# A change to a kernel

A Trainium2 kernel in raw Bass. Each change is traced through the code before it is run; then its result is given, and at the end why.

## The inputs

From the reference program:

~~~python
D_MODEL = 1024
BATCH = 1
SEQ = 1024
DEPTH = 1
DEC_BATCH = 8
DEC_SEQ = 1
PAST_LEN = 1024
PAGE_SIZE = 128
NSA_HEADS = 8
NSA_KV_HEADS = 2
HEAD_DIM = 64
NSA_GROUP = NSA_HEADS // NSA_KV_HEADS
NSA_WIDTH = NSA_HEADS * HEAD_DIM
KV_WIDTH = NSA_KV_HEADS * HEAD_DIM
CMP_BLOCK = 32
SLC_BLOCK = 64
SLC_TOPN = 16
WINDOW = 512
QUERY_BLOCK = 128
ATTN_SCALE = HEAD_DIM ** -0.5
RET_HEADS = 8
RET_KDIM = 64
RET_VDIM = 64
RET_WIDTH = RET_HEADS * RET_VDIM
RET_CHUNK = 128
ROPE_BASE = 10000.0
REL_BUCKETS = 32
REL_MAX_DIST = 1024
EPS = 1e-6
MIX_WIDTH = NSA_WIDTH + RET_WIDTH
SPLIT_WIDTHS = (NSA_WIDTH, KV_WIDTH, KV_WIDTH, KV_WIDTH, KV_WIDTH, KV_WIDTH, KV_WIDTH,
                3 * NSA_HEADS, NSA_WIDTH, RET_HEADS * RET_KDIM, RET_HEADS * RET_KDIM, RET_WIDTH, RET_WIDTH)
IN_WIDTH = sum(SPLIT_WIDTHS)
SPLIT_POINTS = tuple(int(v) for v in np.cumsum(SPLIT_WIDTHS)[:-1])
kernel_name = 'hybrid_nsa_retention_step'
_drawn_inputs = setup_inputs
def setup_inputs(seed: int = 0) -> dict:
    key = jax.random.key(seed)
    ks = jax.random.split(key, 24)
    n_pages = PAST_LEN // PAGE_SIZE
    n_phys = (DEC_BATCH * n_pages * 5) // 4
    win_buf = min(WINDOW, PAST_LEN)
    nrm = lambda k, shape, scale: jax.random.normal(k, shape, jnp.float32) * scale
    pool = (n_phys, PAGE_SIZE, NSA_KV_HEADS, HEAD_DIM)
    flat_in = CMP_BLOCK * HEAD_DIM
    return {
        'x_prompt': nrm(ks[0], (BATCH, SEQ, D_MODEL), 1.0),
        'x_sample': nrm(ks[1], (DEC_BATCH, DEC_SEQ, D_MODEL), 1.0),
        'cache_cmp_k': nrm(ks[2], pool, 1.0),
        'cache_cmp_v': nrm(ks[3], pool, 1.0),
        'cache_slc_k': nrm(ks[4], pool, 1.0),
        'cache_slc_v': nrm(ks[5], pool, 1.0),
        'cache_win_k': nrm(ks[6], (DEC_BATCH, win_buf, NSA_KV_HEADS, HEAD_DIM), 1.0),
        'cache_win_v': nrm(ks[7], (DEC_BATCH, win_buf, NSA_KV_HEADS, HEAD_DIM), 1.0),
        'state_ret': nrm(ks[8], (DEC_BATCH, RET_HEADS, RET_KDIM, RET_VDIM), 1.0),
        'page_table': jax.random.permutation(ks[9], n_phys)[:DEC_BATCH * n_pages].reshape(DEC_BATCH, n_pages).astype(jnp.int32),
        'norm_g': 1.0 + nrm(ks[10], (D_MODEL,), 0.02),
        'w_in': nrm(ks[11], (D_MODEL, IN_WIDTH), D_MODEL ** -0.5),
        'q_norm_g': 1.0 + nrm(ks[12], (HEAD_DIM,), 0.02),
        'k_norm_g': 1.0 + nrm(ks[13], (HEAD_DIM,), 0.02),
        'cmp_pe_k': nrm(ks[14], (CMP_BLOCK, HEAD_DIM), 0.1),
        'cmp_w1_k': nrm(ks[15], (flat_in, HEAD_DIM), flat_in ** -0.5),
        'cmp_w2_k': nrm(ks[16], (HEAD_DIM, HEAD_DIM), HEAD_DIM ** -0.5),
        'cmp_pe_v': nrm(ks[17], (CMP_BLOCK, HEAD_DIM), 0.1),
        'cmp_w1_v': nrm(ks[18], (flat_in, HEAD_DIM), flat_in ** -0.5),
        'cmp_w2_v': nrm(ks[19], (HEAD_DIM, HEAD_DIM), HEAD_DIM ** -0.5),
        'rel_bias': nrm(ks[20], (REL_BUCKETS, NSA_HEADS), 0.5),
        'ret_gn_g': 1.0 + nrm(ks[21], (RET_WIDTH,), 0.02),
        'w_out': nrm(ks[22], (MIX_WIDTH, D_MODEL), MIX_WIDTH ** -0.5),
    }
def setup_inputs(seed=0):
    import zlib
    import numpy as np
    out = dict(_drawn_inputs(seed))
    spreads = {}
    factors = {'cache_slc_k': 6.616,
     'cache_slc_v': 5.36,
     'q_norm_g': 8.0,
     'k_norm_g': 2.808,
     'cmp_pe_k': 8.0,
     'cmp_pe_v': 6.726,
     'rel_bias': 2.704,
     'ret_gn_g': 7.542}
    for name, (base, spread) in spreads.items():
        noise = np.random.default_rng([zlib.crc32(name.encode()), seed]).standard_normal(out[name].shape)
        drawn = base * np.exp(spread * noise) if base else spread * noise
        out[name] = jnp.asarray(drawn.astype(out[name].dtype))
    for name, factor in factors.items():
        out[name] = (out[name] * factor).astype(out[name].dtype)
    return out
~~~

## The kernel

This version passes the check below. Parts that the changes do not touch are left out, as marked.

~~~python
import math
from contextlib import ExitStack
import numpy as np
import concourse.bass as bass
from concourse import mybir
from concourse.alu_op_type import AluOpType as ALU
ACT = mybir.ActivationFunctionType
AX = mybir.AxisListType.X
F32 = mybir.dt.float32
F32R = mybir.dt.float32r
I32 = mybir.dt.int32
P = 128
D = 1024
T = 1024
TT = T // P
NT = TT + 1
B = 8
ROWS = T + B
KT = D // P
H, HKV, G, HD = 8, 2, 4, 64
# ... lines 21 to 27 left out
C_Q, C_KV, C_WG, C_ZN, C_QR, C_KR, C_VR, C_ZR = 0, 512, 1024, 1304, 1816, 2328, 2840, 3352
GROUPS = [("qr", C_QR, 512), ("kr", C_KR, 512), ("vr", C_VR, 512), ("zr", C_ZR, 512),
          ("q", C_Q, 512), ("wg", C_WG, 280), ("kv", C_KV, 512), ("zn", C_ZN, 512)]
KIND = [g[0] for g in GROUPS]
NG = len(GROUPS)
CB = 32
NBP = T // CB
NBS = B * NBP
L_FULL, L_SLC, L_SWIN, L_SCMP = T + P, T, WIN, NBP
O_FULL, O_SLC = 0, L_FULL
L_SKEW = P * (L_FULL + 1) + T
# ... lines 39 to 43 left out
L_TABLE = O_BLK + 35 * CB
N_HOT = -(-L_TABLE // 512)
# ... lines 46 to 49 left out
def rows_of(t):
    return P if t < TT else B
def view(ap, *dims):
    return bass.AP(ap.tensor, ap.offset, [list(ap.ap[0])] + [list(d) for d in dims])
# ... lines 54 to 66 left out
class Memory:
    def __init__(self, nc, at):
        self.nc, self.at = nc, at
    def put(self, name, shape, dtype=F32):
        size = (4 * int(np.prod(shape[1:])) + 31) // 32 * 32
        tensor = self.nc.alloc_sbuf_tensor_at(name, list(shape), dtype, offset=self.at)
        self.at += size
        return tensor
class Shared:
    def __init__(self, nc):
        self.nc, self.semaphores = nc, []
    def semaphore(self, name):
        self.semaphores.append(self.nc.alloc_semaphore(name=name))
# ... lines 80 to 85 left out
def layout(nc, s):
    m = Memory(nc, 16512)
    s.ident = m.put("ident", [P, P])
# ... lines 89 to 95 left out
    s.kh = m.put("k_high", [P, 2, HKV, T], F32R)
    s.k_region = 16512 + 3 * 1024
    s.kl = m.put("k_low", [P, 2, HKV, T], F32R)
    s.v_region = m.at
    s.v = m.put("v_nat", [P, 2, TT, KVW])
    s.rq_region = m.at
    s.qs = m.put("q_stack", [P, H, T], F32R)
    m.at = s.rq_region
# ... lines 104 to 106 left out
    s.kct = m.put("kct", [P, 2, T])
# ... lines 108 to 111 left out
    s.wraw = m.put("w_raw", [P, KT, 512])
    s.wh = m.put("w_high", [P, KT, 512], F32R)
    s.wl = m.put("w_low", [P, KT, 512], F32R)
    s.st_region = m.at
# ... lines 116 to 121 stand in the diff
    s.kgain = tail.put("k_gain", [P, HD])
    s.pet = tail.put("pe_t", [P, 2, CB])
    s.raw_a = Memory(nc, s.w_region).put("raw_pages_a", [P, FIRST, PAGES, P])
    s.c_first = [nc.alloc_semaphore(name=f"c_first{u}") for u in range(FIRST)]
def stores_of(kind, t):
    if kind == "zr" or kind == "zn":
# ... lines 128 to 131 left out
def project(nc, s, io):
    m = Memory(nc, s.k_region)
    rope = m.put("rope", [P, 2, NT, HD])
    rot = m.put("rotated", [P, 2, 512])
    first = Memory(nc, m.at)
# ... lines 137 to 139 left out
    assert first.at <= s.rq_region
    XS = 4
    first.at = s.rq_region + 4 * NT * 512
# ... lines 143 to 150 left out
    qdt = Memory(nc, s.kct_region + 4096).put("qt_decayed", [P, 2, 4, P])
    ktz = m.put("kt_zeroed", [P, H, P])
    scd = m.put("scores", [P, H, P])
    kd = m.put("k_decayed", [P, 512])
# ... lines 155 to 160 stand in the diff
    kgain, pet = s.kgain, s.pet
    qd = Memory(nc, s.k_region).put("q_doubled", [P, 2, D])
# ... lines 163 to 168 stand in the diff
        c[i % 2] += stores_of(kind_of(i), i % NT)
        stored.append(c)
    with ExitStack() as ctx:
        sem = s.semaphore
# ... lines 173 to 179 stand in the diff
            sem("r_turned"), sem("r_qt"), sem("r_qdt"), sem("r_scored"), sem("r_scd"))
        r_kd, r_faded, v_copied, r_out, r_grown, r_state = (
            sem("r_kd"), sem("r_faded"), sem("v_copied"), sem("r_out"), sem("r_grown"), sem("r_state"))
        cen_ready, gn_sq, gn_mean, gn_root, gn_done = (
            sem("cen_ready"), sem("gn_squared"), sem("gn_mean"), sem("gn_root"), sem("gn_done"))
# ... lines 185 to 192 left out
        ident_ready, stat_set, sum_ready, mean_ready, root_ready = (
            sem("ident_ready"), sem("stat_set"), sem("sum_ready"), sem("mean_ready"), sem("root_ready"))
        norm_ready, turned, high_ready, low_ready = (
            sem("norm_ready"), sem("turned"), sem("high_ready"), sem("low_ready"))
        hot_in, mask_set, tab_out, tab_kept, tab_stored = sem("one_hot_in"), sem("mask_set"), sem("tab_out"), sem("tab_kept"), sem("tab_stored")
        block = ctx.enter_context(nc.Block())
        nq = rows_of
        norm_index = lambda kind, t: {"q": 0, "wg": NT, "kv": 2 * NT}[kind] + t
# ... lines 201 to 206 stand in the diff
                    sp.dma_start(s.wraw[:, k, 0:w], io["w_in"][P * k:P * k + P, c0:c0 + w]).then_inc(w_in[k], 16)
            def load_x(t):
                if t >= XS:
                    sp.wait_ge(turned, 2 * (t - XS + 1))
                src = io["xp"][P * t:P * t + P, :] if t < TT else io["xs"]
                sp.dma_start(xt[0:rows_of(t), t % XS, :], src).then_inc(x_in[t % XS], 16)
# ... lines 213 to 216 left out
            sp.wait_ge(w_in[KT - 3], 16)
# ... lines 218 to 225 left out
            sp.wait_ge(tab_kept, N_HOT)
            sp.dma_start(io["table"], tab[:]).then_inc(tab_stored, 16)
            sp.wait_ge(tab_stored, 16)
# ... lines 229 to 232 left out
            for kv, pe_dram in enumerate((io["cmp_pe_k"], io["cmp_pe_v"])):
# ... lines 234 to 238 left out
            for g in range(NG):
                if 1 <= g < NG - 1:
                    load_w(g + 1)
                for t in range(NT):
                    i, kind, slot, n = g * NT + t, KIND[g], (g * NT + t) % 2, rows_of(t)
# ... lines 244 to 251 left out
                    if kind in ("qr", "kr") and t == TT:
                        sp.wait_ge(rot_added, i + 1)
                        src = s.qr if kind == "qr" else s.kr
                        sp.dma_start(io["ret_rows"][g], src[0:B, TT, :]).then_inc(rows_in, 16)
                    if kind == "vr" and t == TT:
                        sp.wait_ge(v_copied, NT)
                        sp.dma_start(io["ret_rows"][2], vr[0:B, t % 2, :]).then_inc(rows_in, 16)
# ... lines 259 to 262 left out
                    if kind == "zr":
# ... lines 264 to 278 left out
                    if kind == "wg" and stores_of(kind, t):
                        sp.wait_ge(k_norm, norm_index(kind, t) + 1)
                        sp.wait_ge(k_copied, t + 1)
                        for j in range(2):
                            if t < TT:
                                to = (io["p_win_k"], io["p_win_v"])[j][r0 - (T - WIN):r0 - (T - WIN) + P, :]
# ... lines 285 to 287 left out
                    if kind == "kv":
                        sp.wait_ge(k_norm, norm_index(kind, t) + 1)
                        sp.wait_ge(k_copied, NT + t + 1)
                        for j, name in enumerate(("cmp_k", "cmp_v", "slc_k", "slc_v")):
                            to = io["prompt_out"][name][r0:r0 + n, :] if t < TT else io["sample_out"][name]
                            sp.dma_start(to, s.st[0:n, slot, KVW * j:KVW * j + KVW]).then_inc(st_stored[slot], 16)
            sp.wait_ge(rows_in, 48)
# ... lines 295 to 298 left out
        def _(pool):
            nc.gpsimd.memset(relx[32:33, :], MASK).then_inc(mask_set, 1)
            pool.wait_ge(mask_set, 1)
            nc.gpsimd.memset(s.ident[:], 0.0).then_inc(ident_ready, 1)
            pool.wait_ge(ident_ready, 1)
            nc.gpsimd.affine_select(out=s.ident[:], in_=s.ident[:], compare_op=ALU.not_equal, fill=1.0, base=0,
                                    pattern=[[-1, P]], channel_multiplier=1).then_inc(ident_ready, 1)
            nc.gpsimd.memset(s.gates[:], 0.0).then_inc(state_set, 1)
            nc.gpsimd.memset(s.qfull[:], 0.0).then_inc(state_set, 1)
            def x_root(t):
                n = rows_of(t)
# ... lines 310 to 319 left out
            for g in range(NG):
                for t in range(NT):
                    i, kind, n = g * NT + t, KIND[g], rows_of(t)
                    if kind in ("qr", "kr"):
# ... lines 324 to 326 left out
                        if g == 0 and t == TT:
                            pool.wait_ge(tab_stored, 16)
# ... lines 329 to 331 left out
                        nc.gpsimd.tensor_tensor(to[0:n, t, :], rot[0:n, 0, :], rot[0:n, 1, :], ALU.add).then_inc(rot_added, 1)
                    if kind == "vr":
# ... lines 334 to 354 left out
        def post_evac_kind(i):
            return kind_of(i) in ("wg", "kv", "q")
        turns_before = lambda kind, t: {"q": 2 * t, "wg": 2 * NT + t, "kv": 3 * NT + 2 * t}[kind]
        @block.scalar
        def _(act):
            own = Chain(act, a_steps)
            def split_w(g, some=range(KT)):
                w = GROUPS[g][2]
                for k in some:
                    act.wait_ge(w_in[k], 16 * (g + 1))
                    if g >= 1:
                        act.wait_ge(w_used, KT * (g - 1) + k + 1)
                    nc.scalar.activation(s.wh[:, k, 0:w], s.wraw[:, k, 0:w], ACT.Copy).then_inc(w_high, 1)
            def stage_free(i):
                if stored[i][i % 2]:
# ... lines 370 to 376 stand in the diff
                        act.wait_ge(r_grown, t - 1)
                    nc.scalar.activation(vr[0:n, t % 2, :], ps, ACT.Copy).then_inc(v_copied, 1)
                if kind in ("zr", "zn"):
                    act.wait_ge(projected, i + 1)
# ... lines 381 to 384 left out
                if kind == "wg":
                    act.wait_ge(projected, i + 1)
# ... lines 387 to 393 left out
                    nc.scalar.activation(s.gates[0:n, t, :], ps[:, 256:280], ACT.Copy).then_inc(gates_raw, 1)
                    v_to = s.v[:, 1, t, :] if t < TT else s.vnew[0:B, 1, :]
                    own.step(nc.scalar.activation(v_to, ps[:, KVW:2 * KVW], ACT.Copy))
                    nc.scalar.activation(s.st[0:n, i % 2, KVW:2 * KVW], ps[:, KVW:2 * KVW], ACT.Copy).then_inc(k_copied, 1)
                if kind == "kv":
                    act.wait_ge(projected, i + 1)
# ... lines 400 to 404 left out
                    own.step(nc.scalar.activation(v_to, ps[:, 3 * KVW:4 * KVW], ACT.Copy))
                    own.step(nc.scalar.activation(s.st[0:n, i % 2, 0:2 * KVW], ps[:, 0:2 * KVW], ACT.Copy))
                    own.sync()
                    nc.scalar.activation(s.st[0:n, i % 2, 3 * KVW:4 * KVW], ps[:, 3 * KVW:4 * KVW], ACT.Copy).then_inc(k_copied, 1)
                if kind == "q":
                    act.wait_ge(projected, i + 1)
                    if t:
                        act.wait_ge(k_mean, t)
                    else:
                        act.wait_ge(gn_mean, TT)
                        act.wait_ge(rows_in, 48)
                    nc.scalar.activation(s.sq[0:n, :], ps, ACT.Square).then_inc(k_sq, 1)
            def high(bank, to, scale=1.0):
                nc.scalar.activation(to, bank, ACT.Copy, scale=scale).then_inc(k_high, 1)
            def post(i):
                kind, t = kind_of(i), i % NT
# ... lines 421 to 440 left out
            def square(t):
                n = rows_of(t)
                act.wait_ge(x_in[t % XS], 16 * (t // XS + 1))
                if t == 0:
                    act.wait_ge(stat_set, 1)
                else:
# ... lines 447 to 452 stand in the diff
                    j = 2 * t + half
                    act.wait_ge(turned, j + 1)
                    nc.scalar.activation(s.xh[:, 4 * half:4 * half + 4, P * t:P * t + n],
                                         view(s.ps[:, 3 + j % 3, 0:1], [P, 4], [1, n]), ACT.Copy).then_inc(high_ready, 1)
            act.dma_start(relx[0:32, :], io["rel_bias"]).then_inc(hot_in, 16)
            act.dma_start(hot[:], io["c_hot"]).then_inc(hot_in, 16)
            _, c0, w0 = GROUPS[0]
            for k in range(KT):
                act.dma_start(s.wraw[:, k, 0:w0], io["w_in"][P * k:P * k + P, c0:c0 + w0]).then_inc(w_in[k], 16)
# ... lines 462 to 465 left out
            split_w(0, range(0, 4))
            square(1)
            split_w(0, range(4, KT))
            square(2)
            x_high(1)
            for g in range(NG):
                for t in range(NT):
                    i = g * NT + t
                    if g == 0 and t + 3 < NT:
# ... lines 475 to 482 stand in the diff
                            act.wait_ge(r_scored, 2 * t)
                        nc.scalar.activation(qt[:], view(s.ps[:, 3, :], [P, 4], [1, P]), ACT.Copy).then_inc(r_qt, 1)
                        for e in range(2):
                            at = slice(HD * e, HD * e + HD)
                            nc.scalar.activation(ktz[at, e:H:2, :], view(s.ps[at, 4, :], [P, 4], [1, P]), ACT.Copy).then_inc(r_qt, 1)
                    if KIND[g] == "zn" and t == 0:
# ... lines 489 to 491 left out
                    if KIND[g] == "vr" and t >= 1:
                        act.wait_ge(cen_ready, t)
# ... lines 494 to 498 left out
        def _(dve):
            own = Chain(dve, v_steps)
            def split_w(g, some=range(KT)):
                w = GROUPS[g][2]
                for k in some:
                    dve.wait_ge(w_high, KT * g + k + 1)
                    nc.vector.tensor_tensor(s.wl[:, k, 0:w], s.wraw[:, k, 0:w], f32(s.wh[:, k, 0:w]),
# ... lines 506 to 513 stand in the diff
                        dve.wait_ge(rot_added, i)
                    own.step(nc.vector.tensor_tensor(view(rot[0:n, 0, :], [HD, H], [1, HD]), view(ps, [HD, H], [1, HD]),
                                                     view(rope[0:n, 0, t, :], [0, H], [1, HD]), ALU.mult))
                    for half in range(2):
# ... lines 518 to 525 left out
                    dve.sem_inc(free, 1)
                if kind == "vr":
                    dve.wait_ge(v_copied, t + 1)
                    dve.sem_inc(free, 1)
                if kind == "zr":
# ... lines 531 to 542 left out
                    dve.sem_inc(free, 1)
                if kind == "zn":
                    dve.wait_ge(silu, NT + t + 1)
                    dve.sem_inc(free, 1)
                if kind in ("wg", "kv", "q"):
# ... lines 548 to 553 left out
                    own.step(nc.vector.tensor_reduce(s.stat[0:n, 0:heads], view(s.sq[0:n, 0:1], [HD, heads], [1, HD]), AX, ALU.add))
                    own.sync()
                    nc.vector.tensor_scalar(s.stat[0:n, 8:8 + heads], s.stat[0:n, 0:heads], 1.0 / HD, EPS,
                                            ALU.mult, ALU.add).then_inc(k_mean, 1)
# ... lines 558 to 593 left out
                    dve.sem_inc(free, 1)
            def post(i):
                kind, t = kind_of(i), i % NT
# ... lines 597 to 622 left out
            def mean(t):
                n = rows_of(t)
                dve.wait_ge(sum_ready, t + 1)
                nc.vector.tensor_scalar(s.stat[0:n, 16 + t:17 + t], s.stat[0:n, t:t + 1], 1.0 / D, EPS,
                                        ALU.mult, ALU.add).then_inc(mean_ready, 1)
            def norm(t):
                n = rows_of(t)
# ... lines 630 to 633 left out
            def x_low(t):
                n = rows_of(t)
                for half in range(2):
                    j = 2 * t + half
                    dve.wait_ge(high_ready, j + 1)
# ... lines 639 to 649 stand in the diff
            for j in range(2):
                keep_table(j)
            x_low(0)
            split_w(0, range(0, 4))
            mean(1)
            split_w(0, range(4, 6))
            norm(1)
            split_w(0, range(6, KT))
            mean(2)
            x_low(1)
            for g in range(NG):
                for t in range(NT):
                    i = g * NT + t
                    if g == 0:
# ... lines 664 to 671 left out
                            own.step(nc.vector.tensor_scalar(s.gain[:, 0:1], s.gain[:, 0:1], HD ** -0.5, None, ALU.mult))
                        if t + 2 < NT:
                            x_low(t + 2)
                        if 1 <= t < N_HOT - 1:
# ... lines 676 to 682 stand in the diff
                        if t >= 2:
                            dve.wait_ge(r_out, t - 1)
                        dve.wait_ge(r_qt, 3 * t + 1)
                        nc.vector.tensor_tensor(qdt[:, t % 2, :, :], view(s.ps[:, 3, :], [P, 4], [1, P]), qdec[:], ALU.mult).then_inc(r_qdt, 1)
                    if KIND[g] == "vr" and t >= 1:
# ... lines 688 to 690 left out
                        for e in range(2):
                            at = slice(HD * e, HD * e + HD)
                            ins = nc.vector.tensor_tensor(state[at, e:H:2, :], faded[at, e:H:2, :],
                                                          view(s.ps[at, 3, HD * e:HD * e + 1], [P, 4], [1, HD]), ALU.add)
# ... lines 695 to 697 left out
                    if KIND[g] == "vr" and t < TT:
                        for e in range(2):
                            dve.wait_ge(r_scored, 2 * t + e + 1)
                            nc.vector.tensor_tensor(scd[:, e:H:2, :], view(s.ps[:, 5 + e, :], [P, 4], [1, P]),
                                                    dec[:, e:H:2, :], ALU.mult).then_inc(r_scd, 1)
                    if KIND[g] == "vr" and t >= 1:
                        retention_norm(nc, s, dve, own, cen, P, s.ps[:, 7, :], r_out, t, gn_done, t - 1, cen_ready, gn_sq, gn_mean)
                    evac(i)
                    if i >= 1 and post_evac_kind(i - 1):
                        post(i - 1)
            own.sync()
# ... lines 709 to 734 stand in the diff
                else:
                    ins.then_inc(projected, 1)
            def turn_ret(t):
# ... lines 738 to 743 left out
                for bank, src in ((3, s.qr), (4, s.kr)):
                    for j in range(4):
                        last = nc.tensor.transpose(s.ps[:, bank, P * j:P * j + P], src[:, t, P * j:P * j + P], s.ident[:])
                last.then_inc(r_turned, 1)
            def score(t):
                pe.wait_ge(r_qt, 3 * (t + 1))
                if t >= 1:
# ... lines 751 to 756 stand in the diff
                    last.then_inc(r_scored, 1)
            def out_ret(c):
                pe.wait_ge(v_copied, c + 1)
                pe.wait_ge(r_scd, 2 * (c + 1))
                pe.wait_ge(r_qdt, c + 1)
                if c >= 1:
                    pe.wait_ge(r_state, c)
                    pe.wait_ge(cen_ready, c)
                for h in range(H):
                    out = s.ps[:, 7, HD * h:HD * h + HD]
                    nc.tensor.matmul(out, scd[:, h, :], vr[:, c % 2, HD * h:HD * h + HD], start=True, stop=False)
                    last = nc.tensor.matmul(out, qdt[:, c % 2, h // 2, :], state[:, h, :], start=False, stop=True)
                last.then_inc(r_out, 1)
            def grow(c):
# ... lines 771 to 776 left out
                for j in range(4):
                    last = nc.tensor.matmul(s.ps[:, 3, P * j:P * j + P], kd[:, P * j:P * j + P], vr[:, c % 2, P * j:P * j + P],
                                            start=True, stop=True)
                last.then_inc(r_grown, 1)
            def post(i):
                kind, t = kind_of(i), i % NT
                n = rows_of(t)
                st = s.st[0:n, i % 2, :]
                one = s.ident[0:n, 0:n]
# ... lines 786 to 819 left out
            def turn_x(t):
                n = rows_of(t)
                pe.wait_ge(norm_ready, t + 1)
                for half in range(2):
# ... lines 824 to 826 left out
                    for c in range(4):
                        k = 4 * half + c
                        last = nc.tensor.transpose(s.ps[:, 3 + j % 3, P * c:P * c + n],
                                                   xt[0:n, t % XS, P * k:P * k + P], s.ident[0:n, 0:n])
                    last.then_inc(turned, 1)
            def table(j):
                if j >= 2:
                    pe.wait_ge(tab_kept, j - 1)
                w = min(512, L_TABLE - 512 * j)
                nc.tensor.matmul(s.ps[0:H, 6 + j % 2, 0:w], relx[:], hot[:, 512 * j:512 * j + w], start=True, stop=True).then_inc(tab_out, 1)
            pe.wait_ge(ident_ready, 2)
# ... lines 838 to 842 left out
            for i in range(n_idx):
                kind, t = kind_of(i), i % NT
                if kind == "qr":
# ... lines 846 to 850 left out
                    if 1 <= t < N_HOT - 1:
# ... lines 852 to 855 left out
                elif kind == "vr":
# ... lines 857 to 867 left out
                    if t >= 1:
                        grow(t - 1)
                        out_ret(t - 1)
                    if 0 < t < TT:
# ... lines 872 to 877 stand in the diff
    heads = lambda ap: view(ap, [HD, H], [1, HD])
    dve.wait_ge(out_sem, out_value)
    if free_value >= 1:
        dve.wait_ge(free_sem, free_value)
    own.step(nc.vector.tensor_reduce(s.stat[0:n, 0:H], heads(bank[0:n]), AX, ALU.add))
# ... lines 883 to 885 left out
    nc.vector.tensor_tensor(heads(cen[0:n, 0:1]), heads(bank[0:n]), view(s.stat[0:n, 16:17], [1, H], [0, HD]),
                            ALU.subtract).then_inc(cen_ready, 1)
    dve.wait_ge(gn_sq, out_value)
    own.step(nc.vector.tensor_reduce(s.stat[0:n, 0:H], heads(s.sq[0:n, 0:1]), AX, ALU.add))
    own.sync()
    nc.vector.tensor_scalar(s.stat[0:n, 8:16], s.stat[0:n, 0:H], 1.0 / HD, EPS, ALU.mult, ALU.add).then_inc(gn_mean, 1)
# ... lines 892 to 894 left out
def persistent_compressed(nc, s):
    m = Memory(nc, s.kct_region)
# ... lines 897 to 902 left out
    s.short = Memory(nc, s.rq_region + 4 * H * T).put("bias_short", [P, H, 2 * NBP])
# ... lines 904 to 909 left out
    s.full = Memory(nc, s.w_region - 4 * TT * H * P).put("bias_full", [P, TT, H, P])
# ... lines 911 to 915 left out
def compress(nc, s, io):
    m = Memory(nc, s.x_region)
# ... lines 918 to 928 left out
    kcs = Memory(nc, s.w_region + 4 * FIRST * PAGES * P).put("kcs", [P, CB, ALL])
# ... lines 930 to 935 left out
    with ExitStack() as ctx:
        sem = s.semaphore
# ... lines 938 to 952 left out
        def load_pages(engine, u, some, loaded):
# ... lines 954 to 956 left out
            for p in some:
# ... lines 958 to 966 left out
        def bank_of(i):
# ... lines 968 to 986 left out
        def _(pool):
# ... lines 988 to 1002 left out
            for j, (_, n) in enumerate(tiles):
# ... lines 1004 to 1008 left out
        def _(act):
# ... lines 1010 to 1012 left out
            for i in by_act:
                act.wait_ge(turned, i + 1)
                nc.scalar.activation(kept_at(i), bank_of(i), ACT.Copy).then_inc(evacuated_a, 1)
# ... lines 1016 to 1021 left out
            for kv in range(2):
                act.wait_ge(first_out, 2 * kv + 2)
                own.step(nc.scalar.activation(shift[:, kv:kv + 1], s.ps[:, 4 + kv, ALL - 1:ALL], ACT.Copy))
                own.sync()
                nc.scalar.activation(hid[:, kv, :], s.ps[:, 4 + kv, 0:NBS + NBP], ACT.Silu, bias=shift[:, kv:kv + 1]).then_inc(silu_out, 1)
                if kv == 1:
                    act.wait_ge(key_turned, 1)
                    nc.scalar.activation(s.ck_h[:], view(s.ps[:, KEYS, 2 * P:2 * P + 1], [P, HKV], [1, NBP]), ACT.Copy).then_inc(key_high, 1)
                for j, (_, n) in enumerate(tiles):
# ... lines 1031 to 1033 left out
                    elif j < 2:
                        own.step(nc.scalar.activation(s.cvs[:, j, :], s.ps[:, OUT_BANK[j], 0:KVW], ACT.Copy))
            own.sync()
        @block.vector
        def _(dve):
# ... lines 1039 to 1044 left out
            def evacuate(u):
# ... lines 1046 to 1048 left out
                for half in range(2):
# ... lines 1050 to 1053 left out
                    nc.vector.tensor_copy(kept_at(i), bank_of(i)).then_inc(evacuated, 1)
            def key_means():
                for j, (_, n) in enumerate(tiles):
                    dve.wait_ge(squared, j + 1)
                    own.step(nc.vector.tensor_reduce(stat[0:n, 8 * j:8 * j + 2], view(sq[0:n, j, 0:1], [HD, 2], [1, HD]), AX, ALU.add))
                    own.sync()
                    nc.vector.tensor_scalar(stat[0:n, 8 * j + 4:8 * j + 6], stat[0:n, 8 * j:8 * j + 2], 1.0 / HD, EPS, ALU.mult, ALU.add).then_inc(meaned, 1)
            def key_norms():
                for j, (_, n) in enumerate(tiles):
# ... lines 1063 to 1091 left out
        def _(pe):
# ... lines 1093 to 1099 left out
            def turn_half(i):
# ... lines 1101 to 1107 left out
                for j in range(4):
                    last = nc.tensor.transpose(s.ps[:, i % 3, P * j:P * j + P], raw(u)[:, 4 * half + j, :], s.ident[:])
# ... lines 1110 to 1127 left out
            def second(kv):
# ... lines 1129 to 1133 left out
                for j, (c0, n) in enumerate(tiles):
                    nc.tensor.matmul(s.ps[0:n, OUT_BANK[j], 0:KVW], hid[:, kv, c0:c0 + n], w2[:, kv, :], start=True, stop=True).then_inc(second_out, 1)
            def turn_keys():
                pe.wait_ge(normed, 1)
                for j in range(2):
                    nc.tensor.transpose(s.ps[:, KEYS, P * j:P * j + P], nat[:, j, :], s.ident[:])
                for h in range(HKV):
                    at = 2 * P + P * h
                    last = nc.tensor.transpose(s.ps[:, KEYS, at:at + NBP], dup[0:NBP, h, :, :].rearrange("p a d -> p (a d)"), s.ident[0:NBP, 0:NBP])
# ... lines 1143 to 1154 left out
def attend_prompt(nc, s, io):
    RP, BANKS = 3, (4, 5, 7)
    m = Memory(nc, s.x_region)
    lf = m.put("full_logits", [P, H, T])
# ... lines 1159 to 1174 left out
    for t in range(TT):
        for br in ("f", "w"):
            n = t + 1 if br == "f" else min(t, WIN // P) + 1
            gi = len(groups)
            if br == "f":
                units.append((t, "c", 0, 2))
                due.append(len(items))
            before = len(items)
            if gi:
                items += [(gi - 1, b) for b in range(groups[gi - 1][3])]
                if groups[gi - 1][1] == "f":
                    items.append((gi - 1, "c"))
# ... lines 1187 to 1190 left out
            groups.append((t, br, first_unit, n))
# ... lines 1192 to 1195 left out
    items_to = [max(k for k, it in enumerate(items) if it[0] == gi and it[1] != "c") + 1 for gi in range(n_g)]
# ... lines 1197 to 1216 left out
    with ExitStack() as ctx:
        sem = s.semaphore
# ... lines 1219 to 1222 left out
        weighed, out_kept, scaled, parted = sem("weighed"), sem("a_out_kept"), sem("a_scaled"), sem("a_parted")
# ... lines 1224 to 1235 left out
        def _(sp):
# ... lines 1237 to 1256 left out
            sp.dma_start(io["y"][T - P:T, 0:512], yt[:, (TT - 1) % 2, :]).then_inc(s.y_last, 16)
# ... lines 1258 to 1260 left out
        def _(pool):
# ... lines 1262 to 1266 left out
            for gi, (t, br, _, _) in enumerate(groups):
# ... lines 1268 to 1273 left out
                pool.wait_ge(parted, 3 * t + (2 if br == "f" else 3))
                nc.gpsimd.tensor_tensor(y, y, part[:, gi % 2, :], ALU.add).then_inc(y_added, 1)
# ... lines 1276 to 1281 left out
        def _(act):
# ... lines 1283 to 1296 left out
            def keep(k):
# ... lines 1298 to 1302 left out
                nc.scalar.activation(pt[:, k % RP, 0, :], bank(k, 0), ACT.Copy).then_inc(taken_a, 1)
            def keep_out(gi):
# ... lines 1305 to 1307 left out
                nc.scalar.activation(ot[:, gi % 2, :], s.ps[:, 6, :], ACT.Copy).then_inc(out_kept, 1)
            nc.scalar.activation(one[:], s.ident[:], ACT.Copy).then_inc(edge_kept, 1)
            act.wait_ge(edge_set, 2)
            nc.scalar.activation(edge_r[:], edge[:], ACT.Copy).then_inc(edge_kept, 1)
# ... lines 1312 to 1324 left out
        def _(dve):
# ... lines 1326 to 1331 left out
            def bias(u):
# ... lines 1333 to 1349 left out
                else:
# ... lines 1351 to 1359 left out
                    nc.vector.tensor_tensor_reduce(out=columns(lg[:, h, 0:1]), in0=columns(pair[:, 0:1]), in1=view(full[:, TT - n, h, 0:1], [H * P, n], [1, P]), scale=-1.0, scalar=-FLOOR,
                                                   op0=ALU.add, op1=ALU.min, accum_out=st[:, S_MIN + H * j + h:S_MIN + H * j + h + 1]).then_inc(biased, 1)
# ... lines 1362 to 1385 left out
            def c_out(k):
# ... lines 1387 to 1393 left out
                dve.sem_inc(parted, 1)
            def branch_out(gi):
# ... lines 1396 to 1412 left out
                dve.sem_inc(parted, 1)
# ... lines 1414 to 1528 left out
def finish(nc, s, io):
# ... lines 1530 to 1598 left out
    with ExitStack() as ctx:
        sem = s.semaphore
# ... lines 1601 to 1605 left out
        w_in = [sem(f"o_w_second{k}") for k in range(KT)]
# ... lines 1607 to 1609 left out
        w_high, w_low, y_high, projected, added = sem("o_w_high"), sem("o_w_low"), sem("o_y_high"), sem("o_projected"), sem("o_added")
# ... lines 1611 to 1634 left out
        def _(sp):
# ... lines 1636 to 1644 left out
            def load_x(t):
# ... lines 1646 to 1648 left out
                sp.dma_start(xr[0:rows_of(t), t % 2, :], src).then_inc(x_in[t % 2], 16)
            def store(t):
                sp.wait_ge(added, done_of(t))
                to = io["yp"][P * t:P * t + P, :] if t < TT else io["ys"]
                sp.dma_start(to, out[0:rows_of(t), t % 2, :]).then_inc(stored[t % 2], 16)
            sp.dma_start(dram(io["scratch"], 0, [24, B], [1, 24]), s.gates[0:B, TT, :]).then_inc(gates_out, 16)
            load_x(0)
            for k in range(KT):
                sp.wait_ge(w_low, k + 1)
                sp.dma_start(raw[:, k, :], io["w_out"][P * k:P * k + P, 512:1024]).then_inc(w_in[k], 16)
# ... lines 1659 to 1666 left out
            for t in range(TT):
# ... lines 1668 to 1683 left out
                if t == 4:
                    load_values(sp, 5, range(PAGES))
                    load_window_values(sp, 5)
                    sp.dma_start(ys[:, 1, :], io["zn"][T:ROWS, :]).then_inc(ys_in, 16)
# ... lines 1688 to 1698 left out
        def _(pool):
# ... lines 1700 to 1706 left out
            for half in range(2):
# ... lines 1708 to 1713 left out
                nc.gpsimd.tensor_copy(both[at, :], s.ident[at, at]).then_inc(zero_c, 1)
# ... lines 1715 to 1738 left out
        def _(act):
            def split_w(g, k):
                act.wait_ge(w_in[k] if g else s.w_first[k], 16)
                nc.scalar.activation(wh[:, k, 512 * g:512 * g + 512], raw[:, k, :], ACT.Copy).then_inc(w_high, 1)
            def keep_keys(b):
# ... lines 1744 to 1746 left out
                nc.scalar.activation(ktr[:, b % 2, 512:1024], bank("k", b, 1), ACT.Copy).then_inc(taken_a, 1)
            def high(t):
                n = rows_of(t)
                if t >= 2:
                    act.wait_ge(projected, done_of(t - 2))
                for half in range(2):
                    act.wait_ge(turned, turn_of["y", t, half] + 1)
                    nc.scalar.activation(yh[:, t % 2, 4 * half:4 * half + 4, 0:n],
                                         view(bank("y", t, half)[:, 0:1], [P, 4], [1, n]), ACT.Copy).then_inc(y_high, 1)
# ... lines 1756 to 1787 left out
        def _(dve):
# ... lines 1789 to 1806 left out
            def add(i):
                t, g = ORDER[i]
                n = rows_of(t)
                dve.wait_ge(projected, i + 1)
# ... lines 1811 to 1815 left out
                tt(out[cols], s.ps[0:n, 6 + i % 2, :], xr[cols], ALU.add).then_inc(added, 1)
            def state_new():
# ... lines 1818 to 1824 left out
                nc.vector.scalar_tensor_tensor(rs[:], rs[:], s.small[:, S_GAM1:S_GAM1 + 1], rp[:], ALU.mult, ALU.add).then_inc(st_ready, 1)
            def state_read():
# ... lines 1827 to 1829 left out
                nc.vector.tensor_reduce(ro[:], view(rp[:, 0, 0:1], [1, HD], [HD, HD // 2]), AX, ALU.add).then_inc(ro_ready, 1)
            def retained_norm():
# ... lines 1832 to 1844 left out
                ts(rstat[:, 2:3], rstat[:, 0:1], 1.0 / HD, EPS, ALU.mult, ALU.add).then_inc(mean, 1)
# ... lines 1846 to 1918 left out
            def chosen():
                dve.wait_ge(o_out, 1)
                for c in range(G):
# ... lines 1922 to 1925 left out
                    nc.vector.scalar_tensor_tensor(on[at, 0, :, :], halves[:, :, 1, :], s.small[at, S_SEL + 3:S_SEL + 4], on[at, 1, :, :],
                                                   ALU.mult, ALU.add).then_inc(o_sel, 1)
# ... lines 1928 to 1975 left out
        def _(pe):
# ... lines 1977 to 2021 left out
            def proj(i, some=range(KT)):
# ... lines 2023 to 2035 left out
                if some[-1] == KT - 1:
                    last.then_inc(projected, 1)
            def turn_weights():
# ... lines 2039 to 2049 left out
                nc.tensor.transpose(to[:, 384:384 + R_], pc[:].rearrange("p a c -> p (a c)"), s.ident[0:R_, 0:R_]).then_inc(turned, 1)
# ... lines 2051 to 2114 left out
    with nc.psum_tensor("ps", [P, 8, 512], F32) as ps:
        s.ps = ps
# ... lines 2117 to 2131 left out
    half = HD // 2
# ... lines 2133 to 2207 left out
~~~

## The check

Each version is built for the chip and then run in the instruction-level simulator with its race detector on. The run must end, and the outputs must be finite and agree with the reference within bounds. A version can fail by a data race, a semaphore race, a deadlock, NaN or inf, wrong values, a read of memory that it has not written, or a refusal by the build. The simulator fills memory that was never written with NaN and refuses most reads of bytes that still belong to an earlier tile.

## Change 1, to the kernel above

~~~diff
--- before.py
+++ after.py
@@ -116,6 +116,8 @@
     s.st = m.put("stage", [P, 2, 512])
     s.sq = m.put("squares", [P, 512])
     s.stat = m.put("stats", [P, 64])
+    s.xrow = m.put("x_sample_turned", [P, KT, B])
+    s.to_rows = m.put("to_rows", [P, B])
     assert m.at <= SB_END, m.at
     tail = Memory(nc, SB_END)
     s.pages = tail.put("page_row", [1, B * PAGES], I32)
@@ -155,6 +157,9 @@
     state = m.put("state", [P, H, HD])
     faded = m.put("state_faded", [P, H, HD])
     cen = m.put("centred", [P, 512])
+    folds = [m.put("row_parts_early", [P, 512]), Memory(nc, s.rq_region + 4 * H * T).put("row_parts_late", [P, 512])]
+    fold = lambda g: folds[g // 4]
+    PART_BANK = 5
     vr = Memory(nc, s.kct_region).put("v_ret", [P, 2, 512])
     assert m.at <= s.rq_region
     m.at = s.k_region
@@ -163,6 +168,13 @@
     n_idx = NG * NT
     G_ = {k: KIND.index(k) for k in KIND}
     kind_of = lambda i: KIND[i // NT]
+    bank_of, uses = [], []
+    for i in range(n_idx):
+        allowed = (0, 1, 2) if i < NT or kind_of(i) == "vr" else (0, 1, 2, 6, 7)
+        last_use = {b: max((j for j, c in enumerate(bank_of) if c == b), default=-1) for b in allowed}
+        bank_of.append(min(allowed, key=lambda b: (last_use[b], b)))
+        uses.append(bank_of[:-1].count(bank_of[-1]))
+    uses_up_to = lambda b, g: bank_of[0:NT * g].count(b)
     stored = [[0, 0]]
     for i in range(n_idx):
         c = list(stored[-1])
@@ -173,7 +185,8 @@
         w_in = [sem(f"w_in{k}") for k in range(KT)]
         table_in, tables_in, w_high, w_low, w_used = sem("page_table_in"), sem("tables_in"), sem("w_high_ready"), sem("w_low_ready"), sem("w_used")
         projected, rows_in, = sem("projected"), sem("ret_rows_out")
-        bank_free = [sem(f"bank_free{b}") for b in range(3)]
+        bank_free = {b: sem(f"bank_free{b}") for b in (0, 1, 2, 6, 7)}
+        part_set, parted, parts_kept, rows_turned = sem("row_part_bank_set"), sem("row_parts"), sem("row_parts_kept"), sem("x_rows_turned")
         st_stored = [sem(f"st_stored{b}") for b in range(2)]
         rot_ready, rot_added = sem("rot_ready"), sem("rot_added")
         r_turned, r_qt, r_qdt, r_scored, r_scd = (
@@ -201,6 +214,8 @@
         @block.sync
         def _(sp):
             def load_w(g):
+                if g >= 2:
+                    sp.wait_ge(parted, g - 1)
                 for k in range(KT):
                     sp.wait_ge(w_low, KT * (g - 1) + k + 1)
                     _, c0, w = GROUPS[g]
@@ -370,7 +385,7 @@
                     act.wait_ge(st_stored[i % 2], 16 * stored[i][i % 2])
             def evac(i):
                 kind, t = kind_of(i), i % NT
-                n, ps = rows_of(t), s.ps[0:rows_of(t), i % 3, :]
+                n, ps = rows_of(t), s.ps[0:rows_of(t), bank_of[i], :]
                 if kind == "vr":
                     act.wait_ge(projected, i + 1)
                     if t >= 2:
@@ -447,6 +462,15 @@
                     act.wait_ge(sum_ready, t)
                 nc.scalar.activation(junk[0:n, :], xt[0:n, t % XS, :], ACT.Square,
                                      accum_out=s.stat[0:n, t:t + 1]).then_inc(sum_ready, 1)
+            def keep_parts(g):
+                w = GROUPS[g][2]
+                act.wait_ge(parted, g)
+                act.wait_ge(projected, g * NT)
+                if g == 1:
+                    act.wait_ge(tab_stored, 16)
+                if g == 4:
+                    act.wait_ge(rows_in, 48)
+                nc.scalar.activation(fold(g)[:, 0:w], s.ps[:, PART_BANK, 0:w], ACT.Copy).then_inc(parts_kept, 1)
             def x_high(t):
                 n = rows_of(t)
                 for half in range(2):
@@ -475,8 +499,10 @@
                         square(t + 3)
                     if g == 0 and t + 2 < NT:
                         x_high(t + 2)
+                    if t == (TT - 1 if g else TT) and g + 1 < NG:
+                        split_w(g + 1)
                     if t == TT and g + 1 < NG:
-                        split_w(g + 1)
+                        keep_parts(g + 1)
                     if KIND[g] == "vr" and t < TT:
                         act.wait_ge(r_turned, t + 1)
                         if t >= 1:
@@ -506,8 +532,8 @@
                                             ALU.subtract).then_inc(w_low, 1)
             def evac(i):
                 kind, t = kind_of(i), i % NT
-                n, ps = rows_of(t), s.ps[0:rows_of(t), i % 3, :]
-                free = bank_free[i % 3]
+                n, ps = rows_of(t), s.ps[0:rows_of(t), bank_of[i], :]
+                free = bank_free[bank_of[i]]
                 if kind in ("qr", "kr"):
                     dve.wait_ge(projected, i + 1)
                     if i >= 1:
@@ -639,11 +665,18 @@
                     cols = (slice(None), slice(4 * half, 4 * half + 4), slice(P * t, P * t + n))
                     nc.vector.tensor_tensor(s.xl[cols], view(s.ps[:, 3 + j % 3, 0:1], [P, 4], [1, n]), f32(s.xh[cols]),
                                             ALU.subtract).then_inc(low_ready, 1)
+                    if t == TT:
+                        nc.vector.tensor_copy(s.xrow[:, 4 * half:4 * half + 4, :], view(s.ps[:, 3 + j % 3, 0:1], [P, 4], [1, n])).then_inc(rows_turned, 1)
+                if t == TT:
+                    dve.wait_ge(rows_turned, 3)
+                    nc.vector.memset(s.ps[:, PART_BANK, :], 0.0).then_inc(part_set, 1)
             def keep_table(j):
                 dve.wait_ge(tab_out, j + 1)
                 w = min(512, L_TABLE - 512 * j)
                 nc.vector.tensor_copy(tab[:, 512 * j:512 * j + w], s.ps[0:H, 6 + j % 2, 0:w]).then_inc(tab_kept, 1)
             nc.vector.memset(s.stat[:], 0.0).then_inc(stat_set, 1)
+            dve.wait_ge(ident_ready, 2)
+            nc.vector.tensor_reduce(s.to_rows[:], view(s.ident[:, 0:1], [1, B], [32, 4]), AX, ALU.add).then_inc(rows_turned, 1)
             dve.wait_ge(scale_in, 32)
             mean(0)
             norm(0)
@@ -676,7 +709,7 @@
                             keep_table(t + 1)
                     if i == 2 * NT:
                         dve.wait_ge(tables_in, 128)
-                    if t == TT and g + 1 < NG:
+                    if t == (TT - 1 if g else TT) and g + 1 < NG:
                         split_w(g + 1)
                     if KIND[g] == "vr" and t < TT:
                         dve.wait_ge(r_turned, t + 1)
@@ -709,26 +742,50 @@
             dve.wait_ge(k_low, 4 * NT)
         @block.tensor
         def _(pe):
+            def sample_rows(g):
+                w = GROUPS[g][2]
+                if g >= 2:
+                    pe.wait_ge(parts_kept, g - 1)
+                else:
+                    pe.wait_ge(part_set, 1)
+                for r in range(2):
+                    for c in range(4):
+                        k = 4 * r + c
+                        pe.wait_ge(w_in[k], 16 * (g + 1))
+                        last = nc.tensor.matmul(s.ps[32 * c:32 * c + B, PART_BANK, 0:w], s.xrow[:, k, :], s.wraw[:, k, 0:w],
+                                                start=(r == 0), stop=(r == 1))
+                last.then_inc(parted, 1)
             def proj(i, some=range(KT)):
                 g, t = i // NT, i % NT
                 n, w = rows_of(t), GROUPS[g][2]
-                if i >= 3 and some[0] == 0:
-                    pe.wait_ge(bank_free[i % 3], (i - 3) // 3 + 1)
+                out = s.ps[0:n, bank_of[i], 0:w]
+                last_tile = TT if g == 0 else TT - 1
+                if some[0] == 0:
+                    if uses[i]:
+                        pe.wait_ge(bank_free[bank_of[i]], uses[i])
+                    if bank_of[i] >= 6 and g == 1:
+                        pe.wait_ge(tab_kept, N_HOT)
+                    if bank_of[i] >= 6 and kind_of(i) == "zr":
+                        pe.wait_ge(r_scd, 2 * TT)
+                        pe.wait_ge(cen_ready, TT)
+                if g and t == TT:
+                    pe.wait_ge(parts_kept, g)
+                    nc.tensor.matmul(out, s.to_rows[:], fold(g)[:, 0:w], start=True, stop=True).then_inc(projected, 1)
+                    return
                 if g == 0 and some[0] == 0:
                     pe.wait_ge(low_ready, 2 * (t + 1))
                 for k in some:
                     if t == 0:
                         pe.wait_ge(w_low, KT * g + k + 1)
                     rows = slice(P * t, P * t + n)
-                    out = s.ps[0:n, i % 3, 0:w]
                     nc.tensor.matmul(out, s.xh[:, k, rows], s.wh[:, k, 0:w], start=(k == 0), stop=False)
                     nc.tensor.matmul(out, s.xh[:, k, rows], s.wl[:, k, 0:w], start=False, stop=False)
                     ins = nc.tensor.matmul(out, s.xl[:, k, rows], s.wh[:, k, 0:w], start=False, stop=(k == KT - 1))
-                    if t == TT and k < KT - 1:
+                    if t == last_tile and k < KT - 1:
                         ins.then_inc(w_used, 1)
                 if some[-1] < KT - 1:
                     return
-                if t == TT:
+                if t == last_tile:
                     ins.then_inc(w_used, 1)
                     pe.wait_ge(w_used, KT * (g + 1))
                     pe.sem_inc(projected, 1)
@@ -751,6 +808,9 @@
                     pe.wait_ge(r_scd, 2 * t)
                 else:
                     pe.wait_ge(state_set, 4)
+                    pe.wait_ge(parts_kept, KIND.index("vr"))
+                    for b in (6, 7):
+                        pe.wait_ge(bank_free[b], uses_up_to(b, KIND.index("vr")))
                 for e in range(2):
                     for j in range(4):
                         last = nc.tensor.matmul(s.ps[:, 5 + e, P * j:P * j + P], ktz[:, 2 * j + e, :], qt[:, j, :], start=True, stop=True)
@@ -872,6 +932,8 @@
                         proj(i, range(5, KT))
                 else:
                     proj(i)
+                if t == (TT if kind == "vr" else 7 if i < NT else 4) and i // NT + 1 < NG:
+                    sample_rows(i // NT + 1)
                 if i >= 1 and post_evac_kind(i - 1):
                     post(i - 1)
 def retention_norm(nc, s, dve, own, cen, n, bank, out_sem, out_value, free_sem, free_value, cen_ready, gn_sq, gn_mean):
~~~

### Trace

1. The hunks in order.
 - Layout: adds `s.xrow` [P,8,8] (256 B) and `s.to_rows` [P,8] (32 B).
 - `project` memory: adds two `folds` buffers and `PART_BANK = 5`.
 - Bank plan: `bank_of`/`uses` over banks 0,1,2 (qr, vr) or 0,1,2,6,7 (the other groups).
 - Semaphores: a `bank_free` dictionary, plus `part_set`, `parted`, `parts_kept`, `rows_turned`.
 - SP: `load_w(g)` waits `parted` >= g-1.
 - ACT: `evac` bank, new `keep_parts`, and `split_w(g + 1)` moved from t=8 to t=7 for g>=1.
 - DVE: `evac` bank, `xrow` copies, a memset of bank 5, the `to_rows` reduce, and the same `split_w` move.
 - PE: `sample_rows`, new `proj` waits, `w_used` now counted at tile 7 for g>=1, a folded matmul for tile 8, extra waits in `score(0)`, and the `sample_rows` call site.

2. Space. `layout` grows by 288 B against `SB_END`. Its total cannot be formed because lines are left out. `row_parts_early` adds 2048 B under the assert against `rq_region`, which likewise cannot be totalled. Growth is small.

3. Is the fold arithmetic right? `view(s.ident[:, 0:1], [1, B], [32, 4])` reduced over the last dim gives to_rows[p,b] = 1 when p is b, b+32, b+64 or b+96. The largest index is 7+96=103, inside the row. `sample_rows` writes partitions 32c..32c+7 for k=c and k=4+c, with `start` at r=0. The PSUM page of the Trainium skill says the clear covers the bank on the written quadrants only, so the four open groups do not disturb each other. Partitions 8..31 of each quadrant hold memset zeros, later finite scores, and meet zeros in `to_rows`. The values hold.

4. Is bank 5 free when it is memset? The last x turn is j=17, bank 3+17%3=5. DVE has waited `high_ready` 18, so ACT has read it. `rows_turned` reaches 1+2=3, so DVE's own copies are complete. PE then waits `part_set` 1, which also covers `to_rows` and `xrow`. Ordered.

5. Can `load_w` overwrite `wraw` while PE reads it? `load_w(g)` waits `parted` >= g-1, which is the end of `sample_rows(g-1)`. For g=2 that is `parted` 1, raised in qr after tile 7. The SP wait closes it.

6. Fold buffer reuse. `keep_parts(g)` waits `projected` >= 9g, which includes the folded matmul of group g-1. The late buffer starts at rq_region+32768, and the earlier contents there belong to the qr/kr rows, whose layout lines are left out. PE's work on them in vr precedes `projected` 36, and `rows_in` 48 covers the row stores. Nothing printed speaks against it.

7. Banks 6 and 7. In kr, PE waits `tab_kept` N_HOT. `score(0)` waits `bank_free[6]` and `bank_free[7]` up to their kr use counts. In zr, `r_scd` 16 and `cen_ready` 8 come first, and both are raised by DVE for vr work that PE has already issued. `uses[i]` counts earlier uses of the same bank, matching one `sem_inc(free, 1)` per evacuation. Sound.

8. Can the moved `split_w` starve PE? For g>=1 ACT now runs `split_w(g + 1)` at t=7, ahead of everything else it does for that tile. Take kr (g=1, t=7). `split_w(2)` waits `w_used` 8+k+1. PE raises these in `proj(16)`, which is a whole `proj(i)` needing only old bank releases. It proceeds.

9. Take vr (g=2, t=7, i=25). `split_w(3)` waits `act.wait_ge(w_used, KT * (g - 1) + k + 1)`, which is 17..24 for k=0..7. After qr and kr `w_used` stands at 16. The rest comes from `proj(25, ...)`, where `last_tile` is 7. Only after the whole split does ACT reach `act.wait_ge(r_turned, t + 1)` and the copies `qt` (reading bank 3) and `ktz` (reading bank 4), which bring `r_qt` from 21 to 24.

10. PE's order at that tile ends `if t >= 1: grow(t - 1); out_ret(t - 1)`, then `if 0 < t < TT:` followed directly by `proj(i, range(5, KT))`. So k=5,6,7 of tile 7, hence `w_used` 22..24, come behind `grow(6)` and `out_ret(6)`. Does anything in front need `r_qt` of tile 7?

11. The calls in 857 to 867 and the waits in 771 to 776 are left out, but printed lines fix the order. `turn_ret(7)` writes banks 3 and 4, and `grow(6)` writes bank 3. DVE in iteration 7 first waits `r_turned` 8 and `r_qt` 22 and reads bank 3 for `qdt`. Only then, under `t >= 1`, does it read bank 3 as grown values for `state`. If `turn_ret(7)` followed `grow(6)`, it would overwrite the grown values before DVE could read them. The starting version is correct, so `turn_ret(7)` precedes `grow(6)`.

12. `grow(6)` then overwrites the bank that ACT's `qt` copy and DVE's `qdt` must read. It has to stand behind ACT's copy, either by its own wait or by `score(7)` with `pe.wait_ge(r_qt, 3 * (t + 1))` = 24 in front of it. Neither can pass, because ACT's `r_qt` stays at 21.

13. The cycle: ACT in `split_w(3)` at k=5 needs `w_used` 22. PE can raise it only in `proj(25, range(5, KT))`, which stands behind `grow(6)`. `grow(6)` needs `r_qt` of at least 22. ACT issues that after `split_w(3)`. DVE cannot help: its own `split_w(3)` waits `w_high` from ACT, and `r_qt` comes from ACT alone. In the old placement at t=8 the block `KIND[g] == "vr" and t < TT` did not run, so the split held back no `r_qt`.

14. Did an earlier tile already supply the counts? `w_used` rises only at `t == last_tile`, so tiles 0..6 of vr add nothing. Did ACT supply `r_qt` 22 in iteration 6? It adds three per iteration, 21 after t=6. Neither escape exists.

15. Remaining places. `split_w(g + 1)` in zr, q, wg, kv sits before whole `proj(i)` calls. The banks of the transposes in PE's `post` are left out, so their overlap with 5, 6, 7 cannot be judged. `projected` at tile 7 is raised after `w_used` 8(g+1), then the folded matmul adds one, so its order holds.

16. Weighing. The arithmetic, bank 5 hand-over and `wraw` reuse hold. The moved `split_w(3)` closes a cycle between ACT and PE at vr tile 7 on every schedule, since both are program order. The forecast is a deadlock in the vr group. The remaining doubt is the unseen PE lines, whose order was inferred from DVE's two reads of bank 3.

Verdict before the run: it deadlocks (chance of passing: 6 in 100).

### Result

The version deadlocked.

~~~text
DeadlockException: Deadlock detected!
simulate(): machine quiescent with 12 timeline(s) still parked — deadlock:
  Core 0: PE waits for ACT, ACT waits for PE.
  Core 0: PE is stuck at I-4049 (EventSemaphore, just before kernel.py:816): r_qt (Sem146) is 21 and must be >= 24. ACT I-1280 (Activation, kernel.py:510) would add 1, but comes 6 instructions after I-1271, where ACT is stuck; 2 more instructions would add to it.
  Core 0: ACT is stuck at I-1271 (Activation, kernel.py:382): w_used (Sem129) is 21 and must be >= 22. PE I-4089 (Matmult, kernel.py:783) would add 1, but comes 35 instructions after I-4049, where PE is stuck; 42 more instructions would add to it.
  Core 0: PL is stuck at I-972 (TensorTensor, kernel.py:355): r_grown (Sem154) is 6 and must be >= 7. PE I-4065 (Matmult, kernel.py:838) would add 1, but comes 14 instructions after I-4049, where PE is stuck; 1 more instruc
~~~

## Trying a fix

Step 13 found this fault: PE waits for `r_qt` 24 (now 21), while ACT inside `split_w(3)` waits for `w_used` 22 (now 21). In vr the split has to follow tile 7's `r_qt` copies on ACT and, because it waits for PE, tile 7's work on DVE too.

~~~diff
--- before.py
+++ after.py
@@ -500,5 +500,5 @@
                     if g == 0 and t + 2 < NT:
                         x_high(t + 2)
-                    if t == (TT - 1 if g else TT) and g + 1 < NG:
+                    if t == (TT if KIND[g] in ("qr", "vr") else TT - 1) and g + 1 < NG:
                         split_w(g + 1)
                     if t == TT and g + 1 < NG:
@@ -710,5 +710,5 @@
                     if i == 2 * NT:
                         dve.wait_ge(tables_in, 128)
-                    if t == (TT - 1 if g else TT) and g + 1 < NG:
+                    if t == (TT if KIND[g] in ("qr", "vr") else TT - 1) and g + 1 < NG:
                         split_w(g + 1)
                     if KIND[g] == "vr" and t < TT:
~~~

At vr tile 8, ACT and DVE have finished tile 7's copies and scores, so PE can reach `w_used` 24 without the split. `keep_parts(3)` still follows the split and needs `sample_rows(3)`, which stands behind `out_ret(7)` but needs nothing later from ACT. No count or space changes. The main risk is a fault hidden in zr or later, above all an overlap of bank 5, 6 or 7 with the transposes of PE's `post`, whose banks are not printed. Chance of passing: 68 in 100.

The patched version passed the check.

The pass confirms that the vr split at tile 8 on both engines cures the fault; the patched version was not run on a chip. It gives up the earlier split in vr alone. The try's reason for DVE, "because it waits for PE", is wrong for the direct wait: DVE's `split_w` waits for `w_high`, which ACT raises. No run tested either hunk alone.

## Why change 1 failed

The rule comes from the code: on one queue, a wait may not stand before the increment that its own producer needs first. The old placement kept to it, because at t = 8 the block under `t < TT` does not run and the split holds back no `r_qt`.

With ACT's split at t = 8, a DVE split left at t = 7 would close another cycle: it would wait for `w_high`, while ACT's iteration 7 waits for `cen_ready` 7, which DVE raises later. A chip would hang on the original cycle too, since it lies in the program.

The trace in hindsight. The forecast was right, with the real cause. Steps 9, 10 and 13 decided it.

Steps 11 and 12 inferred PE's order from left-out lines. The message settles that doubt by naming a wait for `r_qt` to reach 24, which fits the one in `score(7)`. `r_grown` at 6 fits a `grow(6)` not yet reached, and `w_used` at 21 fits k = 0..4 of tile 7 having run before.

The doubts left open in steps 2, 6 and 15 (space, late fold buffer, banks in PE's `post`) are settled for the simulator by the patched version, which keeps those lines.

To carry over. When a block that waits for another engine's count is moved earlier, list what the same queue still owes between the new place and the old one. Then check whether any increment that the awaited count needs stands behind a wait for something on that list.
